# A change to a kernel

A Trainium2 kernel in Tile. Each change is traced through the code before it is run; then its result is given, and at the end why.

## The inputs

From the reference program:

~~~python
D_MODEL = 1024
BATCH = 1
SEQ = 512
DEPTH = 1
CHUNK = 64
Q_BLOCK = 128
GDN_HEADS = 4
GDN_HEAD_DIM = 128
GDN_WIDTH = GDN_HEADS * GDN_HEAD_DIM
GDN_CONV = 4
SB_HEADS = 8
SB_HEAD_DIM = 64
SB_WIDTH = SB_HEADS * SB_HEAD_DIM
SC_GROUPS = 8
SC_WIDTH = 512
SC_CONV = 3
N_BRANCH = 3
BRANCH_WIDTH = 512
D_FF = 4 * D_MODEL
EPS = 1e-6
_SIZES = (3 * GDN_WIDTH,
          GDN_WIDTH,
          GDN_HEADS,
          GDN_HEADS,
          3 * SB_WIDTH,
          SC_WIDTH,
          SC_WIDTH,
          SC_WIDTH,
          N_BRANCH * D_MODEL)
IN_PROJ_WIDTH = sum(_SIZES)
SPLIT_POINTS = tuple(int(s) for s in np.cumsum(_SIZES)[:-1])
DEPTH_2 = 2
N_A_LAYERS = max(1, DEPTH_2 // 2)
N_B_LAYERS = DEPTH_2 - N_A_LAYERS
SSM_GROUP = 16
SSM_GROUPS = D_MODEL // SSM_GROUP
SSM_STATE = 64
STEP_MIN = 1e-3
STEP_MAX = 1e-1
N_HEADS = 16
QK_NOPE_DIM = 64
QK_ROPE_DIM = 32
QK_DIM = QK_NOPE_DIM + QK_ROPE_DIM
V_DIM = 64
Q_LORA_RANK = 384
KV_LORA_RANK = 256
ROPE_THETA = 10000.0
def setup_inputs(seed=0):
    out = dict(first_inputs(seed))
    for name, value in second_inputs(seed + 1).items():
        if name != "x":
            out[name + "_2"] = value
    return out
def setup_inputs(seed=0):
    import zlib
    import numpy as np
    out = dict(_drawn_inputs(seed))
    spreads = {}
    factors = {'gdn_norm_w': 7.394,
     'norm_mix_post': 3.52,
     'norm_ffn_pre': 3.852,
     'norm_ffn_post': 4.439,
     'mix_norm_2': 8.0,
     'ffn_norm_2': 4.333,
     'ssm_lambda_re_2': 64.0,
     'ssm_lambda_im_2': 32.416,
     'ssm_log_step_2': 20.327,
     'ssm_b_re_2': 31.357,
     'ssm_b_im_2': 34.733,
     'ssm_c_re_2': 34.672,
     'ssm_c_im_2': 40.939,
     'kv_in_norm_2': 8.0,
     'mla_kv_a_norm_2': 8.0,
     'mla_k_nope_norm_2': 8.0,
     'mla_k_rope_norm_2': 8.0,
     'mla_q_a_norm_2': 8.0,
     'mla_q_nope_norm_2': 8.0,
     'mla_q_rope_norm_2': 8.0}
    for name, (base, spread) in spreads.items():
        noise = np.random.default_rng([zlib.crc32(name.encode()), seed]).standard_normal(out[name].shape)
        drawn = base * np.exp(spread * noise) if base else spread * noise
        out[name] = jnp.asarray(drawn.astype(out[name].dtype))
    for name, factor in factors.items():
        out[name] = (out[name] * factor).astype(out[name].dtype)
    return out
~~~

## The kernel

This version passes the check below. Parts that the changes do not touch are left out, as marked.

~~~python
import math
from contextlib import ExitStack, contextmanager
import numpy as np
import concourse.bass as bass
import concourse.tile as tile
from concourse import mybir
F32 = mybir.dt.float32
F32R = mybir.dt.float32r
I32 = mybir.dt.int32
ALU = mybir.AluOpType
AF = mybir.ActivationFunctionType
AX = mybir.AxisListType
P = 128
T = 512
D = 1024
KB = D // P
# ... lines 17 to 43 left out
POOL_SPLITS = ("w_gdn",)
# ... lines 45 to 61 left out
class Stream:
    RAW, SUB = 1024, 512
    def __init__(self, kern, name, plan, eng=None, first=RAW):
        self.k, self.name, self.plan, self.eng, self.first = kern, name, plan, eng, first
        self.src = kern.ins[name]
        assert sum(w for w, _ in plan) == self.src.shape[1]
# ... lines 68 to 77 left out
    def next(self):
        k = self.k
        if self.pos >= self.raw_end:
            n, _ = self.ahead(self.RAW if self.pos else self.first, self.src.shape[1])
            self.raw_base, self.raw_end = self.pos, self.pos + n
            self.raw = k.wp.tile([P, n], F32, name="wraw", tag="wraw", bufs=3, padded_shape=[P, self.RAW])
            k.nc.sync.dma_start(out=self.raw, in_=self.src[:, self.pos:self.raw_end])
        if self.pos >= self.end:
            n, blocks = self.ahead(self.SUB, self.raw_end)
            self.base, self.end = self.pos, self.pos + n
            raw = self.raw[:, self.pos - self.raw_base:self.end - self.raw_base]
            self.hi = k.wp.tile([P, n], F32R, name="whi", tag="whi", bufs=4, padded_shape=[P, self.SUB])
            self.lo = k.wp.tile([P, n], F32R, name="wlo", tag="wlo", bufs=4, padded_shape=[P, self.SUB])
            if all(g is None for _, _, g in blocks):
                k.split(self.hi, self.lo, raw, self.eng)
            else:
                for o, w, g in blocks:
                    s = slice(o, o + w)
                    if g is None:
                        k.split(self.hi[:, s], self.lo[:, s], raw[:, s], self.eng)
                    else:
                        k.split_scaled(self.hi[:, s], self.lo[:, s], raw[:, s], g)
        w = self.plan[self.i][0]
        s = slice(self.pos - self.base, self.pos - self.base + w)
        self.pos += w
        self.i += 1
        return self.hi[:, s], self.lo[:, s]
class Kern:
    def __init__(self, ctx, tc, ins, out, dbg=None):
# ... lines 107 to 110 left out
        self.cp = ctx.enter_context(tc.tile_pool(name="cp", bufs=1))
        self.wp = ctx.enter_context(tc.tile_pool(name="wp", bufs=3))
        self.dp = ctx.enter_context(tc.tile_pool(name="dp", bufs=1, space=bass.MemoryType.DRAM))
        self.sp = ctx.enter_context(tc.tile_pool(name="sp", bufs=2))
    GLOBAL = {"h": 16, "x": 8}
    @contextmanager
    def phase(self, name, banks, **slots):
        with self.tc.tile_pool(name=name, bufs=1) as pool, \
                self.tc.tile_pool(name=name + "_ps", bufs=1, space=bass.MemoryType.PSUM) as pp:
            self.pool, self.slots, self.pp, self.banks = pool, slots, pp, banks
            yield
    def slot(self, tag, dt=F32, name=None):
        if tag in self.GLOBAL:
            pool, n = self.cp, self.GLOBAL[tag]
        else:
            pool, n = self.pool, self.slots[tag]
        return pool.tile([P, T], dt, name=name or tag, tag=tag, bufs=n)
    def tmp(self, tag=None, dt=F32, shape=(P, T), bufs=2):
        if tag is None:
            return self.slot(self.ttag, dt)
        return self.sp.tile(list(shape), dt, name=tag, tag=tag, bufs=bufs)
    def ps(self, kind="d"):
        return self.pp.tile([P, T], F32, name="ps_" + kind, tag="ps_" + kind, bufs=self.banks[kind])
    def pieces(self, k, a, b):
        per = T // (a * b)
        t = [self.tmp() for _ in range(-(-k // per))]
# ... lines 137 to 148 left out
    def last_on(self, eng):
        return self.last[eng.engine]
    def pump(self, side, n=1):
        nc = self.nc
        fore = dict(self.last)
        with ExitStack() as ctx:
            for eng in (nc.vector, nc.scalar, nc.tensor, nc.gpsimd):
                if eng.engine in fore:
                    ctx.enter_context(self.tc.issue_after(fore[eng.engine]))
            for _ in range(n):
                next(side, None)
        fore[nc.gpsimd.engine] = self.last[nc.gpsimd.engine]
        self.last = fore
    def tt(self, out, a, b, op, eng=None):
        self.note((eng or self.nc.vector).tensor_tensor(out=out, in0=a, in1=b, op=op))
    def ts(self, out, a, s1, op0, s2=None, op1=None, eng=None):
        kw = {} if op1 is None else {"op1": op1}
        (eng or self.nc.vector).tensor_scalar(out=out, in0=a, scalar1=s1, scalar2=s2, op0=op0, **kw)
    def stt(self, out, a, s, b, op0, op1, eng=None):
        (eng or self.nc.vector).scalar_tensor_tensor(out=out, in0=a, scalar=s, in1=b, op0=op0, op1=op1)
    def act(self, out, a, fn=AF.Copy, **kw):
        self.note(self.nc.scalar.activation(out, a, fn, **kw))
    def split(self, hi, lo, src, eng=None):
        self.act(hi, src)
        self.tt(lo, src, hi.bitcast(F32), ALU.subtract, eng)
    def split_scaled(self, hi, lo, src, scale):
        self.act(hi, src, scale=scale)
        self.stt(lo, src, scale, hi.bitcast(F32), ALU.mult, ALU.subtract)
# ... lines 177 to 183 left out
    def pair_out(self, hi, lo, n, v, p):
# ... lines 185 to 194 left out
        for h in range(2):
            hs = slice(h * 256, h * 256 + 256)
# ... lines 197 to 207 left out
    def stream(self, name, width=P, gain=None, **kw):
        eng = self.nc.gpsimd if name in POOL_SPLITS else None
        n = self.ins[name].shape[1] // width
        return Stream(self, name, [(width, gain and gain(i)) for i in range(n)], eng, **kw)
# ... lines 212 to 220 left out
    def dense_step(self, ps, st, x, k, nk):
        for p in ps:
            wh, wl = st.next()
            self.passes(p[:wh.shape[-1]], [(wh, wl) + tuple(x)], start=(k == 0), stop=(k == nk - 1))
    def dense_into(self, ps, st, xs, start=True, stop=True):
        nk = len(xs)
        for k in range(nk):
            wh, wl = st.next()
# ... lines 229 to 231 left out
    def rsqrt(self, m, shape, tag="", out=None, k=1):
        y = self.tmp("rq_y" + tag, shape=shape)
        a = self.tmp("rq_a" + tag, shape=shape)
        yi = y.bitcast(I32)
        self.ts(yi, m.bitcast(I32), 1, ALU.logical_shift_right, -1, ALU.bitwise_xor)
# ... lines 237 to 246 left out
    def sq_acc(self, acc, src, first, eng=None):
        if first:
            self.act(acc, src, AF.Square)
        else:
            sq = self.tmp()
            self.act(sq, src, AF.Square)
            self.tt(acc, acc, sq, ALU.add, eng)
# ... lines 254 to 270 left out
    def rms_cols(self, accs, offset=None):
# ... lines 272 to 278 left out
        rs = self.cp.tile([P, 4], F32, name="rs_cols", tag="rs_cols", bufs=2)
        return self.rsqrt(m, (P, 4), out=rs, k=32)
    def keep_warm(self, n):
        if n:
            ps = self.ps("d")
            with self.tc.issue_after(self.last_on(self.nc.tensor)):
                for _ in range(n):
                    self.note(self.nc.tensor.matmul(ps[:, 0:P], lhsT=self.ones, rhs=self.ident, start=True, stop=True))
    def spread_ps(self, cols):
        ps = self.ps("s")
        for c in range(4):
            self.note(self.nc.tensor.transpose(ps[:, c * P:(c + 1) * P], cols[:, c:c + 1].to_broadcast([P, P]),
                                               self.ident))
        return ps
    def spread(self, cols):
        out = self.cp.tile([P, T], F32, name="rsb", tag="rsb", bufs=1)
        self.act(out, self.spread_ps(cols))
        return out
    def load_constants(self):
        nc = self.nc
        self.cst = self.cp.tile([P, 5 * P], F32, name="cst")
        self.cols = self.cp.tile([P, NCOLS], F32, name="cols")
        self.rows = self.cp.tile([P, NROWS], F32, name="rows")
        nc.scalar.dma_start(out=self.cols, in_=self.ins["cols"])
        self.ident = self.cst[:, 0:P]
        self.upper = self.cst[:, P:2 * P]
        self.cumneg = self.cst[:, 2 * P:3 * P]
        self.mstrict = self.cst[:, 3 * P:4 * P]
        self.minclT = self.cst[:, 4 * P:5 * P]
        self.ones = self.cp.tile([P, P], F32, name="ones")
# ... lines 309 to 314 stand in the diff
        acc = self.tmp("acc")
        for k in range(KB):
            x.append(self.slot("gp" if k < 6 else "gm", name="xin"))
            nc.scalar.dma_start(out=x[k], in_=self.ins["x"][:, k * T:(k + 1) * T])
        warm = self.ps("s")
        for _ in range(12):
            self.mm(warm[:, 0:P], self.ones, self.ones)
        st = self.gdn_stream = self.stream("w_gdn", first=512)
        ps = self.gdn_first = [self.ps("p") for _ in range(4)]
# ... lines 324 to 333 left out
    def conv_block(self, ps, scale, taps, ntap, out):
# ... lines 335 to 337 left out
        for d in range(1, ntap):
            self.stt(out[:, d:], x[:, :T - d], taps[ntap - 1 - d], out[:, d:], ALU.mult, ALU.add)
    def gdn_project(self):
        tiles = {}
        st, first = self.gdn_stream, self.gdn_first
        for part in "kqv":
            for h in range(4):
                blk = {"q": 0, "k": 4, "v": 8}[part] + h
# ... lines 346 to 349 left out
                self.act(t, c, AF.Silu)
                tiles[part, h] = t
        self.gdn = dict(tiles=tiles)
    def gdn_decay(self):
        ps = self.dense(self.stream("w_ab", 8), self.xs, M=8)
        abT = self.tmp()[:8]
        self.act(abT, ps[:8])
# ... lines 357 to 367 stand in the diff
        self.nc.vector.reciprocal(out=beta, in_=e)
        a = self.tmp("g_a", shape=H)
        self.tt(a, ab[:, :, 0:4], self.row("dt_bias").unsqueeze(1).to_broadcast(list(H)), ALU.add)
        s = self.tmp("g_s", shape=H)
# ... lines 372 to 387 stand in the diff
        self.act(t, x, AF.Abs)
        self.act(t, t, AF.Exp, scale=-1.0)
        self.act(t, t, AF.Ln, bias=1.0)
        self.stt(out, x, 0.0, t, ALU.max, ALU.add)
    def gdn_chunk_prep(self, c):
        nc, G = self.nc, self.gdn
        cs = slice(c * P, (c + 1) * P)
        H4 = [P, 4, P]
        v3 = lambda t: t.rearrange("p (h n) -> p h n", h=4)
        bc = lambda t: t[:, c, :].unsqueeze(2).to_broadcast(H4)
        def tok(part):
            ps = self.ps("p")
            for h in range(4):
                nc.tensor.transpose(ps[:, h * P:(h + 1) * P], G["tiles"][part, h][:, cs], self.ident)
# ... lines 402 to 408 left out
        for h in range(4):
            self.mm(pG[:, h * P:(h + 1) * P], G["g"][:, c, h:h + 1].to_broadcast([P, P]), self.upper)
        t1 = self.slot("gp", name="t1")
        self.tt(v3(t1), v3(pG), bc(G["G"]), ALU.subtract)
        eGb = self.slot("gp", name="eGb")
        self.act(eGb, pG, AF.Exp)
        gl = self.tmp("gl", shape=(P, 4), bufs=4)
        nc.vector.tensor_copy(out=gl, in_=v3(eGb)[:, :, P - 1])
        kdf = self.tmp("kdf", shape=(P, 4))
        self.act(kdf, v3(t1)[:, :, P - 1], AF.Exp)
        dA = self.slot("gp", name="dA")
        self.tt(v3(dA), v3(t1), self.mstrict.unsqueeze(1).to_broadcast(H4), ALU.add)
        self.act(dA, dA, AF.Exp, scale=-1.0)
        self.tt(v3(dA), v3(dA), bc(G["beta"]), ALU.mult)
        dT = self.slot("gl", name="dT")
        self.tt(v3(dT), v3(t1), self.minclT.unsqueeze(1).to_broadcast(H4), ALU.add)
# ... lines 425 to 434 left out
        rc = lambda i: y[:, 4 * i:4 * i + 4].unsqueeze(2).to_broadcast(H4)
# ... lines 436 to 440 left out
        self.tt(v3(kd), v3(kt), kdf.unsqueeze(2).to_broadcast(H4), ALU.mult, nc.gpsimd)
# ... lines 442 to 448 left out
        self.tt(v3(vb), v3(tok("v")), bc(G["beta"]), ALU.mult)
        pa, pq = self.ps("p"), self.ps("p")
        for h in range(4):
            hs = slice(h * P, (h + 1) * P)
# ... lines 453 to 457 left out
        I4 = self.ident.unsqueeze(1).to_broadcast(H4)
        I2 = self.ident.unsqueeze(1).to_broadcast([P, 2, P])
        v2 = lambda t: t.rearrange("p (h n) -> p h n", h=2)
        mk = lambda l: self.lmask[l - 1].unsqueeze(1).to_broadcast(H4)
        L = self.slot("gm", name="L")
        self.tt(v3(L), v3(A), mk(1), ALU.mult, nc.gpsimd)
        self.tt(v3(L), I4, v3(L), ALU.subtract)
        R = self.slot("gm", name="R")
        self.nc.vector.transpose(out=R, in_=L)
        for l in range(2, N_LEVELS + 1):
# ... lines 468 to 472 left out
            half = [slice(g * 2 * P, g * 2 * P + 2 * P) for g in range(2)]
            def product(a, b, g):
                ps = self.ps("p")[:, 0:2 * P]
                for h in range(2):
                    hs = slice((2 * g + h) * P, (2 * g + h + 1) * P)
                    self.mm(ps[:, h * P:h * P + P], a[:, hs], b[:, hs])
                return ps
            for g, c_ in enumerate(half):
                self.tt(v2(E[:, c_]), I2, v2(product(Al, R, g)), ALU.subtract)
# ... lines 482 to 489 left out
        return dict(kT=kT, kd=kd, qd=qd, vb=vb, aq=aq, R=R, gl=gl)
    def gdn_chunk_step(self, c, w, S):
        nc, G = self.nc, self.gdn
        H4 = [P, 4, P]
        v3 = lambda t: t.rearrange("p (h n) -> p h n", h=4)
        hs = [slice(h * P, (h + 1) * P) for h in range(4)]
        if S is not None:
# ... lines 497 to 500 left out
            self.tt(v3(X), v3(pk), G["beg"][:, c, :].unsqueeze(2).to_broadcast(H4), ALU.mult)
            self.tt(X, w["vb"], X, ALU.subtract)
# ... lines 503 to 510 left out
        if c < 3:
# ... lines 512 to 517 left out
            else:
                Sg = self.slot("gs", name="Sg")
                self.tt(v3(Sg), v3(S), w["gl"].unsqueeze(2).to_broadcast(H4), ALU.mult, nc.gpsimd)
# ... lines 521 to 533 left out
        self.tt(v3(on), v3(po), ro.unsqueeze(2).to_broadcast(H4), ALU.mult)
# ... lines 535 to 537 left out
        cs = slice(c * P, (c + 1) * P)
        for h in range(4):
            self.stt(self.ya[h][:, cs], pt[:, hs[h]], self.col("gdn_norm"), self.sgate[h][:, cs],
# ... lines 541 to 552 left out
    def gdn_core(self):
        lm = [self.slot("x", name="lmask") for _ in range(2)]
        for i in range(2):
            n = min(4, N_LEVELS - 4 * i) * P
            self.nc.scalar.dma_start(out=lm[i][:, 0:n], in_=self.ins["lmask"][:, i * T:i * T + n])
        self.lmask = [lm[i // 4][:, (i % 4) * P:(i % 4 + 1) * P] for i in range(N_LEVELS)]
        self.ya = [self.slot("y", name="ya") for _ in range(4)]
# ... lines 560 to 564 left out
    def short_conv(self):
        st = self.stream("w_sc")
        self.yc = []
        rsb2 = self.cp.tile([P, T], F32, name="rsb2", tag="rsb2", bufs=1)
# ... lines 569 to 581 left out
    def gates(self):
        st = self.stream("w_gates")
        self.gsc = [self.dp.tile([P, T], F32, name=f"gsc{i}") for i in range(24)]
        for i in range(24):
# ... lines 586 to 589 left out
            yield
    def stick_breaking(self, side):
        nc = self.nc
        cn = self.cp.tile([P, 2 * P], F32R, name="cumr")
# ... lines 594 to 613 left out
        self.yb = [(self.slot("x", F32R, name="ybh"), self.slot("x", F32R, name="ybl")) for _ in range(4)]
# ... lines 615 to 621 left out
        next(side)
        with self.tc.issue_after(pre):
            self.sb_units(stages, st, qk, V, side)
    def sb_units(self, stages, st, qk, V, side):
        n = len(stages)
        live = {}
        for i in range(n + 2):
            next(side, None)
            if i % 3 == 1:
                next(side, None)
# ... lines 632 to 638 left out
            if 2 <= i and i % 2:
                m, _, u = stages[i - 2]
                self.sb_out(m, u, V, (live.pop(i - 3), live.pop(i - 2)))
        for _ in side:
            pass
    def sb_qk(self, st):
        H = (slice(0, 64), slice(64, 128))
# ... lines 646 to 654 left out
        for h, r in enumerate(H):
            o = H[1 - h]
# ... lines 657 to 659 left out
            self.tt(q[o], t[0][r], q[r].bitcast(F32), ALU.subtract)
            for d in (r, o):
                self.act(kh[d], t[1][r])
            for d in (r, o):
                self.tt(kl[d], t[1][r], kh[r].bitcast(F32), ALU.subtract)
# ... lines 665 to 669 left out
    def sb_scores(self, par, u, qk):
        q, kh, kl = qk[par]
        tq = slice(u * 256, u * 256 + 256)
        nb = u + 1
        z = [self.ps("p") for _ in range(nb)]
        for i in range(2 * nb):
            ks = slice(i * P, (i + 1) * P)
# ... lines 677 to 730 left out
    def merge(self):
# ... lines 732 to 738 left out
        after = self.last_on(self.nc.scalar)
# ... lines 740 to 759 left out
        for k in range(KB):
            self.nc.scalar.dma_start(out=old[k], in_=self.ins["x"][:, k * T:(k + 1) * T])
# ... lines 762 to 770 left out
    def post_norm(self, wo, accs, gain, old, gain_next, keep=True, offset=None, warm=(0, 0)):
# ... lines 772 to 775 left out
        rsb = self.cp.tile([P, T], F32, name="rsb", tag="rsb", bufs=1)
# ... lines 777 to 810 left out
    def ffn_relu2(self, x, hs, gain_post, gain_next, side):
# ... lines 812 to 815 left out
        offset = self.cp.tile([P, 4], F32, name="rs2", tag="rs2", bufs=1)
        self.stt(offset, self.rms_sums, EPS / D, self.rms_sums, ALU.mult, ALU.mult)
        accs = []
        part = [self.slot("part") for _ in range(KB)]
        NQ = FF1_PARTS
        for qt in range(NQ):
            f = self.inter(32 // NQ)
            for j in range(32 // NQ):
                ps = first.pop(0) if first else self.dense(s1, hs)
                r = self.tmp()
                self.act(r, ps, AF.Relu)
# ... lines 827 to 833 stand in the diff
                    self.act(part[m], ps)
                else:
                    self.tt(part[m], ps, part[m], ALU.add)
                self.pump(side)
                if qt == NQ - 1:
                    self.sq_accs(accs, part[m], m)
        for _ in side:
            pass
        return self.post_norm(part, accs, gain_post, x, gain_next, offset=offset, warm=(10, 8))
    def ffn_swiglu(self, layer, x, gain, last=False):
# ... lines 844 to 847 left out
        for half in range(2):
# ... lines 849 to 859 left out
            for m in range(KB):
                ps = self.dense(s2, f)
                if last and half == 1:
                    o = self.tmp()
                    self.tt(o, ps, x[m], ALU.add)
                    self.nc.sync.dma_start(out=self.out[:, m * T:(m + 1) * T], in_=o)
                else:
                    self.tt(x[m], ps, x[m], ALU.add)
        return x
    def small(self, n=1):
        if self.sm_left < n:
            self.sm_tile = self.slot("sy", name="small")
            self.sm_left = 16
        o = (16 - self.sm_left) * 32
        self.sm_left -= n
        return self.sm_tile[:, o:o + 32 * n]
    def cmul(self, out_r, out_i, ar, ai, br, bi, t1, t2, eng=None, conj=False):
        eng = eng or self.nc.vector
        self.tt(out_r, ar, br, ALU.mult, eng)
        self.tt(t1, ai, bi, ALU.mult, eng)
        self.tt(out_r, out_r, t1, ALU.add if conj else ALU.subtract, eng)
# ... lines 881 to 890 stand in the diff
        self.stt(r, n, -0.693359375, xc, ALU.mult, ALU.add)
        self.stt(r, n, 2.12194440e-4, r, ALU.mult, ALU.add)
        self.ts(q, r, 1.0 / math.factorial(8), ALU.mult)
        for i in range(7, 0, -1):
            self.stt(q, q, 1.0 / math.factorial(i), r, ALU.add, ALU.mult)
        self.ts(q, q, 1.0, ALU.add)
# ... lines 897 to 904 stand in the diff
    def sincos(self, sin, cos, phi, k):
        M = 12582912.0
        self.ts(k, phi, 1.0 / (2.0 * math.pi), ALU.mult, M, ALU.add)
        self.ts(k, k, M, ALU.subtract)
        for c in TWO_PI:
            self.stt(phi, k, -c, phi, ALU.mult, ALU.add)
        self.ts(phi, phi, 3.1415925, ALU.min, -3.1415925, ALU.max)
# ... lines 912 to 915 left out
    def s5_prepare(self):
        nc = self.nc
        self.sm_left = 0
        yield
        par = self.cp.tile([P, 4 * 32], F32, name="s5par")
        nc.scalar.dma_start(out=par, in_=self.ins["s5par"])
        lr, li, ls, self.s5d = (par[:, i * 32:(i + 1) * 32] for i in range(4))
        self.rho = self.cp.tile([P, 32], F32, name="rho")
        pw = self.cp.tile([P, 2 * 32], F32, name="s5pw")
# ... lines 925 to 934 stand in the diff
        phi, kk, sn, cs = ph[0][:, 0:256], ph[0][:, 256:], ph[1][:, 0:256], ph[1][:, 256:]
        self.tt(phi[:, 0:32], li, step, ALU.mult)
        for j in range(1, 8):
            self.ts(phi[:, j * 32:(j + 1) * 32], phi[:, 0:32], float(2 ** (j + 1)), ALU.mult)
        self.sincos(sn, cs, phi, kk)
        self.tt(ar, dec, cs[:, 0:32], ALU.mult)
        self.tt(ai, dec, sn[:, 0:32], ALU.mult)
        yield
        den, fr, fi, am, rd = (self.small() for _ in range(5))
        self.tt(den, lr, lr, ALU.mult)
        self.tt(t1, li, li, ALU.mult)
        self.tt(den, den, t1, ALU.add)
        nc.vector.reciprocal(out=rd, in_=den)
        self.ts(am, ar, -1.0, ALU.add)
        self.tt(fr, am, lr, ALU.mult)
        self.tt(t1, ai, li, ALU.mult)
        self.tt(fr, fr, t1, ALU.add)
        self.tt(fr, fr, rd, ALU.mult)
        self.tt(fi, ai, lr, ALU.mult)
        self.tt(t1, am, li, ALU.mult)
        self.tt(fi, fi, t1, ALU.subtract)
        self.tt(fi, fi, rd, ALU.mult)
        self.s5m = [self.dp.tile([P, 7 * T], F32, name=f"s5m{b}") for b in range(8)]
        self.s5z4 = [[self.slot("sz") for _ in range(7)]]
        for zb in self.s5z4:
# ... lines 960 to 1010 stand in the diff
            zv = z.rearrange("p (a s h k) -> p a s h k", a=4, s=4, h=2)
# ... lines 1012 to 1024 stand in the diff
            for a in range(4):
                nc.tensor.transpose(pt[:, a * P:(a + 1) * P], Z[part][:, a * P:(a + 1) * P], self.ident)
# ... lines 1027 to 1033 stand in the diff
            for part in range(2):
                self.mm(pk[:, cs_], CZ[part][:, cs_], Z[part][:, cs_], start=(part == 0), stop=(part == 1))
        lt = zb[4]
        lv = lt.rearrange("p (a n) -> p a n", a=4)
        pv = pk.rearrange("p (a n) -> p a n", a=4)
        for i in range(4):
            r = slice(32 * i, 32 * i + 32)
            self.act(lv[r, :, 0:32 * (i + 1)], pv[r, :, (3 - i) * 32:])
        yield
        pl = self.ps("p")
        for a in range(4):
            nc.tensor.transpose(pl[:, a * P:(a + 1) * P], lt[:, a * P:(a + 1) * P], self.ident)
        L = self.slot("so", name="s5L")
        for a in range(4):
            g = m * 4 + a
# ... lines 1049 to 1073 stand in the diff
        self.ones0 = self.pool.tile([P, P], F32, name="ones0", tag="ones0", bufs=1)
        self.nc.gpsimd.memset(self.ones0, 1.0)
        self.nc.gpsimd.memset(self.ones0[:, 0:1], 0.0)
        self.s5u = [self.dp.tile([P, T], F32, name=f"s5u{m}") for m in range(KB)]
        self.s5z = [self.dp.tile([P, T], F32, name=f"s5z{m}") for m in range(KB)]
        U, z = [], []
        w = {}
# ... lines 1081 to 1126 left out
    def s5_matrices(self, m, tag, js):
        mats = [self.slot(tag) for j in js]
        for t, j in zip(mats, js):
            self.nc.scalar.dma_start(out=t, in_=self.s5m[m][:, j * T:(j + 1) * T])
        return mats
    def s5_scan(self, m, U):
        nc = self.nc
        A = [slice(a * P, (a + 1) * P) for a in range(4)]
        (BR, BI), (ER, EI) = self.s5_matrices(m, "matB", (1, 2)), self.s5_matrices(m, "matE", (5, 6))
        pr, pi = self.ps("p"), self.ps("p")
        for a in A:
            self.mm(pr[:, a], BR[:, a], U[:, a])
        for a in A:
            self.mm(pi[:, a], BI[:, a], U[:, a])
        br, bi, t1, t2 = (self.slot("sa", name=n) for n in ("s5br", "s5bi", "s5t1", "s5t2"))
        self.tt(br, pr, ER, ALU.mult)
        self.tt(t1, pi, EI, ALU.mult)
        self.tt(br, br, t1, ALU.add, nc.gpsimd)
        self.tt(bi, pi, ER, ALU.mult)
        self.tt(t2, pr, EI, ALU.mult)
        self.tt(bi, bi, t2, ALU.subtract, nc.gpsimd)
# ... lines 1148 to 1151 left out
        for o, i_ in ((sr, br), (si, bi)):
            nc.vector.tensor_tensor_scan(out=o, data0=rho, data1=i_, initial=0.0, op0=ALU.mult, op1=ALU.add)
        return ER, EI, sr, si
    def s5_states(self, ER, EI, sr, si):
        nc = self.nc
        v4 = lambda t: t.rearrange("p (a c) -> p a c", a=4)
        Xr, Xi, t1, t2 = (self.slot("sx", name=n) for n in ("s5Xr", "s5Xi", "s5t1", "s5t2"))
# ... lines 1159 to 1164 left out
        self.tt(f(t1), f(EI), f(si), ALU.mult)
        self.tt(g(Xr), g(Xr), f(t1), ALU.subtract, nc.gpsimd)
        self.tt(g(Xi), f(ER), f(si), ALU.mult)
        self.tt(f(t2), f(EI), f(sr), ALU.mult)
        self.tt(g(Xi), g(Xi), f(t2), ALU.add, nc.gpsimd)
        return Xr, Xi
    def s5_out(self, m, U, Xr, Xi):
        nc = self.nc
        v4 = lambda t: t.rearrange("p (a c) -> p a c", a=4)
        A = [slice(a * P, (a + 1) * P) for a in range(4)]
        L, CR, CI = self.s5_matrices(m, "matC", (0, 3, 4))
        py = self.ps("s")
# ... lines 1177 to 1188 left out
    def rope_tables(self):
        nc = self.nc
        sh = [P, 4, 16]
        posi = self.tmp("m_posi", dt=I32, shape=(P, 4))
# ... lines 1193 to 1196 left out
        self.tt(w[0], pos.unsqueeze(2).to_broadcast(sh), self.row("inv_freq").unsqueeze(1).to_broadcast(sh), ALU.mult)
        self.sincos(w[1], w[2], w[0], w[3])
        tabs = {}
        for nm in ("q", "k"):
            g = self.row(nm + "_rope")
            t = self.cp.tile([P, 4, 4, 16], F32, name="rope_" + nm)
            for i, (src, half) in enumerate(((w[2], 0), (w[1], 1), (w[1], 0), (w[2], 1))):
                gb = g[:, half * 16:half * 16 + 16].unsqueeze(1).to_broadcast(sh)
# ... lines 1205 to 1207 left out
    def rope(self, out, x, tab, sh):
        n = math.prod(sh[1:])
        t = [self.tmp() for _ in range(-(-n // 128))]
        names = "abcd"[:len(sh) - 1]
        dims = {c: s for c, s in zip(names, sh[1:])}
        per = T // n
        t = [t[i // per][:, i % per * n:(i % per + 1) * n].rearrange(
            f"p ({' '.join(names)}) -> p {' '.join(names)}", **dims) for i in range(4)]
# ... lines 1216 to 1220 left out
        self.tt(out[..., 0:16], t[0], t[1], ALU.subtract)
# ... lines 1222 to 1232 left out
    def latent_scale(self, accs, sizes, name):
# ... lines 1234 to 1242 left out
        out = self.cp.tile([P, 2, n, 4], F32, name="ls_" + name)
        yv = y.rearrange("p (i c) -> p i c", i=n)
        self.tt(out[:, 0], yv, self.rs.unsqueeze(1).to_broadcast([P, n, 4]), ALU.mult)
        self.tt(out[:, 1], out[:, 0], out[:, 0], ALU.mult)
        return [(out[:, 0, i], out[:, 1, i]) for i in range(n)]
    def mla(self, x):
        nc = self.nc
        tabs = self.rope_tables()
        wide = self.cp.tile([P, T], F32, name="rsb2", tag="rsb2", bufs=1)
# ... lines 1252 to 1254 left out
        st = Stream(self, "w_mla_a", [(w, self.col("kv_in", k)) for k in range(KB) for w in widths]
                    + [(P, self.col("mix1", k)) for _ in range(3) for k in range(KB)])
        first = self.dense_group(st, hs, "ddp")
        self.rs = self.rms_cols([self.pre_acc])
        self.rs2 = self.cp.tile([P, 4], F32, name="rs2", tag="rs2", bufs=1)
# ... lines 1260 to 1272 left out
        self.tt(krt, pt[:, 0:P].rearrange("p (c n) -> p c n", c=4), r[1][0].unsqueeze(2).to_broadcast(s3), ALU.mult)
        krope = self.cp.tile(s3, F32, name="krope")
        self.rope(krope, krt, lambda i: tabs["k"][:, i], [P, 4, 16])
        sa = st
        plans = dict(k=[(256, None)] * 2, q=[(384, None)] * 3, o=[(P, None)] * 16)
        plans["v"] = plans["k"]
        st = Stream(self, "w_heads", [b for part in HEADS_ORDER for b in plans[part[0]]], nc.gpsimd)
        heads = [{} for _ in range(4)]
        copy_k = lambda x: nc.gpsimd.tensor_copy(out=x, in_=krope.unsqueeze(2).to_broadcast([P, 4, 4, 32]))
        tab_q = lambda i: tabs["q"][:, i].unsqueeze(2).to_broadcast([P, 4, 4, 16])
        make = dict(k=lambda t: self.mla_tokens(t, st, lat["kv"], 64, copy_k),
# ... lines 1284 to 1286 left out
        def more(n):
            for part in (next(order) for _ in range(n)):
                g = int(part[1])
                if part[0] == "o":
                    yield from self.mla_wo(outs[g], st, x)
                else:
                    t = heads[g][part[0]] = []
                    yield from make[part[0]](t)
                    yield
        for _ in more(MLA_EARLY):
            pass
        lat["q"] = self.mla_latent([self.dense(sa, hs, kind="z") for _ in range(3)], "q_a")
        lat["q"] = (lat["q"][0], self.latent_scale((lat["q"][1],), (3 * P,), "q")[0])
        for _ in more(MLA_FIRST - MLA_EARLY):
# ... lines 1301 to 1304 left out
        for n in range(32 + MLA_AHEAD):
            if n < 32:
                g, l, u = units[n]
                if n % 8 == 0:
                    parts = (6 - MLA_FIRST, 4, 4, 1)[g]
                    total = sum(MLA_PIECES[p[0]] for p in HEADS_ORDER[done:done + parts])
                    done, side, taken = done + parts, more(parts), 0
# ... lines 1312 to 1322 left out
            if n < 24 or n >= 24 + MLA_AHEAD:
                for _ in range(round(total * MLA_PACE[n % 8]) - taken):
                    next(side, None)
                taken = max(taken, round(total * MLA_PACE[n % 8]))
        for _ in more(1):
            pass
        return x
    def mla_wo(self, os_, st, x):
        for m in range(KB):
            ps = self.dense(st, os_)
            self.tt(x[m], ps, x[m], ALU.add)
            yield
    def token_major(self, st, lat, width):
        w = [st.next() for _ in lat]
        per = T // width
        for c in range(4):
            if c % per == 0:
                ps = self.ps("d")
            cs = slice(c * P, (c + 1) * P)
            o = ps[:, c % per * width:(c % per + 1) * width]
            self.passes(o, [(lat[i][0][:, cs], lat[i][1][:, cs]) + w[i] for i in range(len(lat))])
            yield c, o
    def mla_tokens(self, head, st, latent, nq, rot):
        nc = self.nc
        cl, (r, r2) = latent
        tok = self.pool.tile([P, 4, 4, 96], F32, name="tok", tag="tok", bufs=4)
        parts = [(0, 64)] if nq == 64 else [(0, 64), (64, 96)]
        n = len(parts)
        sh = [P, n, 4, 4]
        ssq = self.tmp(f"m_ssq{n}", shape=sh)
        for c, ps in self.token_major(st, cl, 4 * nq):
# ... lines 1354 to 1359 left out
            yield
        m = self.tmp(f"hs_m{n}", shape=sh)
        for i, (lo, hi) in enumerate(parts):
            self.stt(m[:, i], ssq[:, i], 1.0 / (hi - lo), r2.unsqueeze(2).to_broadcast([P, 4, 4]), ALU.mult, ALU.mult)
        self.ts(m, m, EPS, ALU.add)
        y = self.rsqrt(m.rearrange("p i c h -> p (i c h)"), (P, 16 * n), f"h{n}")
        s = self.tmp(f"hs_s{n}", shape=sh)
        yv = y.rearrange("p (i c h) -> p i c h", i=n, c=4)
        for i in range(n):
            self.tt(s[:, i], yv[:, i], r.unsqueeze(2).to_broadcast([P, 4, 4]), ALU.mult)
        yield
        scaled = lambda i, w: s[:, i].unsqueeze(3).to_broadcast([P, 4, 4, w])
# ... lines 1372 to 1375 left out
        yield
# ... lines 1377 to 1379 left out
    def mla_values(self, head, st, latent):
        cl, (r, r2) = latent
        for c, ps in self.token_major(st, cl, 256):
            head.append(self.slot("v", F32R, name="v"))
            self.value_split(head[c], ps, r[:, c:c + 1])
            yield
    def mla_qk(self, l, q, k):
        qk = []
        for src, gcol in ((q, "qk_q"), (k, "qk_k")):
# ... lines 1389 to 1394 left out
            self.stt(lo, pt[:96], gc, hi.bitcast(F32), ALU.mult, ALU.subtract)
# ... lines 1396 to 1400 left out
    def mla_probs(self, u, qk, wide):
        nc = self.nc
        (qh, ql), (kh, kl) = qk
        sc = 1.0 / math.sqrt(96)
        nb = u + 1
        z = [self.ps("z") for _ in range(nb)]
        p = [self.slot("mp") for _ in range(nb)]
        mx = self.tmp("a_mx", shape=(P, 2), bufs=4)
        sm = self.tmp("a_sm", shape=(P, 2), bufs=4)
        cols = []
        for a, (b, c0) in enumerate(self.mla_place(u)):
# ... lines 1412 to 1414 left out
            ts_ = slice(i * P, (i + 1) * P)
            self.passes(z[b][:, c0:c0 + N], [(qh[:, ts_], ql[:, ts_], kh[:, 0:N], kl[:, 0:N])])
            cs = slice(c0, c0 + n)
            cols.append((b, cs))
            if a == 0:
                nc.gpsimd.memset(p[b][:, c0 + n:c0 + n + P], 0.0)
            nc.vector.tensor_tensor_reduce(out=p[b][:, cs], in0=z[b][:, cs], in1=wide[:, 4 * P - n:], scale=1.0,
                                           scalar=-3e38, op0=ALU.add, op1=ALU.max, accum_out=mx[:, a:a + 1])
        self.ts(mx, mx, -sc, ALU.mult)
        for a, (b, cs) in enumerate(cols):
            self.act(p[b][:, cs], p[b][:, cs], AF.Exp, scale=sc, bias=mx[:, a:a + 1], accum_out=sm[:, a:a + 1])
        nc.vector.reciprocal(out=sm, in_=sm)
        for a, (b, cs) in enumerate(cols):
            self.ts(p[b][:, cs], p[b][:, cs], sm[:, a:a + 1], ALU.mult, eng=nc.gpsimd if a else None)
        return p
    def mla_turn(self, u, p):
        place = self.mla_place(u)
        hl = []
        for b in range(u + 1):
            pt = self.ps("p")
            for j in (2 * b, 2 * b + 1):
                for a, (bi, c0) in enumerate(place):
                    oo = j % 2 * 256 + a * P
                    self.nc.tensor.transpose(pt[:, oo:oo + P], p[bi][:, c0 + j * P:c0 + (j + 1) * P], self.ident)
# ... lines 1439 to 1447 left out
    def dump_blocks(self, name, tiles):
        if name in self.dbg:
            for h, tl in enumerate(tiles):
# ... lines 1451 to 1454 left out
                self.nc.sync.dma_start(out=self.dbg[name][:, h * T:(h + 1) * T], in_=tl)
    def build(self):
        self.load_constants()
        with self.phase("mix", dict(d=3, p=4, s=1), qkv=12, gl=12, gp=6, gm=6, gs=5, y=8, t=4, tg=1):
# ... lines 1459 to 1468 left out
            self.mark("sb")
            self.stick_breaking(self.gates())
            self.dump_blocks("ya", self.ya)
            self.dump_blocks("yb", self.yb)
            self.dump_blocks("yc", self.yc)
            self.mark("merge")
            wo, accs, old = self.merge()
# ... lines 1476 to 1482 stand in the diff
        with self.phase("s5", dict(d=4, p=3, s=1), ut=4, U=5, matB=4, matE=6, matC=6, sa=6, sb=4, sx=7, rf=2, zz=6, t=4):
            self.mark("s5")
            x = self.s5_layer(x, hs)
            self.dump_blocks("x3", x)
        with self.phase("ffn2", dict(d=6, s=2), f=22, t=8):
            self.mark("ffn2")
            x = self.ffn_swiglu(0, x, "ffn0")
            self.dump_blocks("x4", x)
        with self.phase("mla", dict(d=2, z=2, p=3, s=1), c=10, v=8, os=4, mp=7, pt=8, tm=3, t=3):
# ... lines 1492 to 1497 stand in the diff
def lay(w):
    k, m = w.shape
    return w.reshape(k // P, P, m // P, P).transpose(1, 2, 0, 3)
def first_group(w, n):
    return np.concatenate([w[:, :n].transpose(0, 2, 1, 3).reshape(P, -1), w[:, n:].reshape(P, -1)], 1)
def host_arrays(inp):
    f = np.float32
# ... lines 1505 to 1507 left out
    A["x"] = x.T.reshape(KB, P, T).transpose(1, 0, 2).reshape(P, KB * T)
# ... lines 1509 to 1534 left out
    pairs = lambda t: t.reshape(32, 2, 64, -1).transpose(1, 2, 0, 3).reshape(P, -1)
    ls = np.repeat(sq["ssm_log_step_2"][0][:, None], 64, 1)
    d = sq["ssm_d_2"][0].reshape(32, 32)
    A["s5par"] = np.concatenate([pairs(sq["ssm_lambda_re_2"][0]), pairs(sq["ssm_lambda_im_2"][0]), pairs(ls),
                                 np.tile(d.T, (4, 1))], 1)
    A["s5b"] = np.concatenate([pairs(sq["ssm_b_re_2"][0]), pairs(sq["ssm_b_im_2"][0])], 1)
    tr = lambda t: pairs(t.transpose(0, 2, 1))
# ... lines 1542 to 1551 left out
    parts = dict(k=kvb[:, 0], v=kvb[:, 1], q=qb, o=wo)
    parts = [parts[part[0]][int(part[1])] for part in HEADS_ORDER]
    A["w_heads"] = np.concatenate(parts, 1)
    A["pos"] = sq["positions_2"][0].reshape(4, P).T
# ... lines 1556 to 1560 left out
    vec = lambda v: v.reshape(-1, P).T
# ... lines 1562 to 1568 left out
    put("ffn1", vec(sq["ffn_norm_2"][1]))
# ... lines 1570 to 1590 left out
def kernel(**inputs):
# ... lines 1592 to 1597 left out
    out = nc.dram_tensor("out", (P, KB * T), F32, kind="ExternalOutput").ap()
# ... lines 1599 to 1601 left out
    got = r.results[0]["out"].reshape(P, KB, T)
    return np.ascontiguousarray(got.transpose(2, 1, 0).reshape(1, T, D))
~~~

## The check

Each version is built for the chip and then run in the instruction-level simulator with its race detector on. The run must end, and the outputs must be finite and agree with the reference within bounds. A version can fail by a data race, a semaphore race, a deadlock, NaN or inf, wrong values, a read of memory that it has not written, or a refusal by the build. The simulator fills memory that was never written with NaN and refuses most reads of bytes that still belong to an earlier tile. Tile gives a tile its slot at its first write; tiles of one tag take their slots in the order in which the code first writes them, while other ready work may be reordered; a deadlock over slots is found when the kernel is built.

## Change 1, to the kernel above

~~~diff
--- before.py
+++ after.py
@@ -309,6 +309,16 @@
         nc.vector.memset(self.ones, 1.0)
         warm = self.cp.tile([P, 1], F32, name="warm")
         self.act(warm, self.ones[:, 0:1])
+        self.pad(self.cp, 112)
+        self.slot("h")
+        for _ in range(2):
+            self.cp.tile([P, 4], F32, name="rs_cols", tag="rs_cols", bufs=2)
+        self.gdn_small = {n: self.cp.tile([P, 4, w], F32, name=n) for n, w in
+                          (("ab", 8), ("beta", 4), ("gdecay", 4), ("gcum", 4), ("beg", 4))}
+        self.pad(self.cp, 16)
+    def pad(self, pool, n):
+        self.pads = getattr(self, "pads", 0) + 1
+        pool.tile([P, n], F32, name=f"pad{self.pads}", bufs=1)
     def first_norm(self):
         nc = self.nc
         self.xs, x = [], []
@@ -357,11 +367,11 @@
         pt = self.ps("s")
         for c in range(4):
             self.nc.tensor.transpose(pt[:, c * 8:(c + 1) * 8], abT[:, c * P:(c + 1) * P], self.ident[:8, :8])
-        ab = self.cp.tile([P, 4, 8], F32, name="ab")
+        ab = self.gdn_small["ab"]
         self.tt(ab, pt[:, 0:32].rearrange("p (c h) -> p c h", c=4),
                 self.rs.unsqueeze(2).to_broadcast([P, 4, 8]), ALU.mult)
         H = (P, 4, 4)
-        beta = self.cp.tile(list(H), F32, name="beta")
+        beta = self.gdn_small["beta"]
         e = self.tmp("g_e", shape=H)
         self.act(e, ab[:, :, 4:8], AF.Exp, scale=-1.0)
         self.ts(e, e, 1.0, ALU.add)
@@ -372,16 +382,16 @@
         self.softplus(s, a, self.tmp("g_t", shape=H))
         ea = self.tmp("g_ea", shape=(P, 4))
         self.act(ea, self.row("a_log"), AF.Exp)
-        g = self.cp.tile(list(H), F32, name="gdecay")
+        g = self.gdn_small["gdecay"]
         self.tt(g, s, ea.unsqueeze(1).to_broadcast(list(H)), ALU.mult)
         self.ts(g, g, -1.0, ALU.mult)
         pg = self.ps("s")
         self.mm(pg[:, 0:16], self.upper, g.rearrange("p c h -> p (c h)"))
-        G = self.cp.tile(list(H), F32, name="gcum")
+        G = self.gdn_small["gcum"]
         self.act(G.rearrange("p c h -> p (c h)"), pg[:, 0:16])
         eG = self.tmp("eG", shape=H)
         self.act(eG, G, AF.Exp)
-        beg = self.cp.tile(list(H), F32, name="beg")
+        beg = self.gdn_small["beg"]
         self.tt(beg, beta, eG, ALU.mult)
         self.gdn.update(beta=beta, g=g, G=G, beg=beg)
     def softplus(self, out, x, t):
@@ -827,7 +837,7 @@
                 self.stt(r, ps, 0.0, r, ALU.max, ALU.mult)
                 self.split(f[j][0], f[j][1], r)
                 if qt or j > 2:
-                    self.pump(side, 2 if j % 4 == 3 else 1)
+                    self.pump(side)
             for m in range(KB):
                 ps = self.dense(s2, f)
                 if qt == 0:
@@ -881,10 +891,14 @@
         self.tt(out_i, ar, bi, ALU.mult, eng)
         self.tt(t2, ai, br, ALU.mult, eng)
         self.tt(out_i, out_i, t2, ALU.subtract if conj else ALU.add, eng)
-    def exp_exact(self, out, x):
-        n, r, q, e = (self.small() for _ in range(4))
+    def cmul2(self, out, a, fr, fi, t1, t2):
+        self.tt(t1, a, fr, ALU.mult)
+        self.tt(t2, a, fi, ALU.mult)
+        self.tt(out[:, 0], t1[:, 0], t2[:, 1], ALU.subtract)
+        self.tt(out[:, 1], t1[:, 1], t2[:, 0], ALU.add)
+    def exp_exact(self, out, x, scratch):
+        n, r, q, e, xc, *two = scratch
         M = 12582912.0
-        xc = self.small()
         self.ts(xc, x, 100.0, ALU.min, -115.0, ALU.max)
         self.ts(n, xc, 1.0 / math.log(2.0), ALU.mult, M, ALU.add)
         self.ts(n, n, M, ALU.subtract)
@@ -897,8 +911,8 @@
         self.ts(e, n, 0.5, ALU.mult, M, ALU.add)
         self.ts(e, e, M, ALU.subtract)
         self.tt(n, n, e, ALU.subtract)
-        for h in (e, n):
-            i = self.small().bitcast(I32)
+        for h, t in zip((e, n), two):
+            i = t.bitcast(I32)
             self.ts(i, h, 127.0, ALU.add, 8388608.0, ALU.mult)
             self.tt(q, q, i.bitcast(F32), ALU.mult)
         self.nc.vector.tensor_copy(out=out, in_=q)
@@ -925,10 +939,11 @@
         ph = [self.slot("sy", name="s5ph") for _ in range(2)]
         ar, ai = pw[:, 0:32], pw[:, 32:64]
         step, dec, t1, t2 = (self.small() for _ in range(4))
-        self.exp_exact(step, ls)
+        scratch = [self.small() for _ in range(7)]
+        self.exp_exact(step, ls, scratch)
         yield
         self.tt(t1, lr, step, ALU.mult)
-        self.exp_exact(dec, t1)
+        self.exp_exact(dec, t1, scratch)
         self.tt(t1, dec, dec, ALU.mult)
         self.tt(self.rho, t1, t1, ALU.mult)
         yield
@@ -960,51 +975,63 @@
             for z in zb:
                 nc.gpsimd.memset(z, 0.0)
         yield
+        eb = self.pool.tile([P, 2 * T], F32, name="s5eb", tag="s5eb", bufs=1)
+        self.s5eb = eb.rearrange("p (x a c) -> p x a c", x=2, a=32)
+        nc.gpsimd.memset(self.s5eb[:, 0, :, 0:1], 1.0)
+        nc.gpsimd.memset(self.s5eb[:, 1, :, 0:1], 0.0)
+        for k in range(4):
+            self.s5_double(self.s5eb, k, slice(0, 32), sn, cs)
+            if k:
+                yield
         for hf in range(2):
             yield from self.s5_half(hf, fr, fi, ar, ai, sn, cs)
+    def s5_scratch(self, *dims):
+        n = 2 * math.prod(dims)
+        names = "abc"[:len(dims)]
+        return [self.slot("sy", name="s5t")[:, 0:n].rearrange(
+            f"p (x {' '.join(names)}) -> p x {' '.join(names)}", x=2, **dict(zip(names, dims))) for _ in range(2)]
+    def s5_double(self, e, k, pairs, sn, cs):
+        n, w = 1 << k, pairs.stop - pairs.start
+        o = (k + 1) * 32 + pairs.start
+        fac = [q[:, o:o + w].unsqueeze(1).unsqueeze(3).to_broadcast([P, 2, w, n]) for q in (cs, sn)]
+        self.cmul2(e[:, :, :, n:2 * n], e[:, :, :, 0:n], *fac, *self.s5_scratch(w, n))
     def s5_half(self, hf, fr, fi, ar, ai, sn, cs):
         nc = self.nc
         NP, K = 16, 16
         ps_ = slice(hf * NP, (hf + 1) * NP)
         W = NP * K
-        sh = [P, NP, K]
-        v = lambda t: t.rearrange("p (a k) -> p a k", k=K)
-        b3 = lambda t: t[:, ps_].unsqueeze(2).to_broadcast(sh)
-        tb, tc_ = ([v(t[:, 0:W]), v(t[:, W:2 * W])] for t in (self.slot("sy", name="s5t") for _ in range(2)))
+        v = lambda t: t.rearrange("p (x a k) -> p x a k", x=2, k=K)
+        b3 = lambda t: t[:, ps_].unsqueeze(1).unsqueeze(3).to_broadcast([P, 2, NP, K])
         raw = [self.slot("sy", name="s5raw") for _ in range(2)]
         for r, nm in zip(raw, ("s5b", "s5c")):
             for q in range(2):
                 nc.scalar.dma_start(out=r[:, q * W:(q + 1) * W],
                                     in_=self.ins[nm][:, q * 512 + hf * W:q * 512 + (hf + 1) * W])
-        br, bi = v(raw[0][:, 0:W]), v(raw[0][:, W:])
-        cr, ci = v(raw[1][:, 0:W]), v(raw[1][:, W:])
-        big = lambda: self.pool.tile([P, 4 * W], F32, name="s5pw", tag="s5pw", bufs=4)
-        Br, Bi, Cr, Ci = big(), big(), big(), big()
-        pw = lambda t, n: v(t[:, n * W:(n + 1) * W])
+        B, C = (self.pool.tile([P, 8 * W], F32, name="s5pw", tag="s5pw", bufs=2) for _ in range(2))
+        pw = lambda t, n: v(t[:, 2 * n * W:2 * (n + 1) * W])
         yield
-        self.cmul(pw(Br, 3), pw(Bi, 3), b3(fr), b3(fi), br, bi, *tb)
+        self.cmul2(pw(B, 3), v(raw[0]), b3(fr), b3(fi), *self.s5_scratch(NP, K))
         yield
         for n in (2, 1, 0):
-            self.cmul(pw(Br, n), pw(Bi, n), b3(ar), b3(ai), pw(Br, n + 1), pw(Bi, n + 1), *tb)
+            self.cmul2(pw(B, n), pw(B, n + 1), b3(ar), b3(ai), *self.s5_scratch(NP, K))
             yield
         def c_powers():
-            prev = cr, ci
+            prev = v(raw[1])
             for n in range(4):
-                self.cmul(pw(Cr, n), pw(Ci, n), b3(ar), b3(ai), prev[0], prev[1], *tc_, nc.gpsimd)
-                prev = pw(Cr, n), pw(Ci, n)
+                self.cmul2(pw(C, n), prev, b3(ar), b3(ai), *self.s5_scratch(NP, K))
+                prev = pw(C, n)
                 yield
         c_pw = c_powers()
         for b in range(4):
-            for _ in self.s5_block(hf * 4 + b, b, Br, Bi, Cr, Ci, cr, ci, sn, cs):
+            for _ in self.s5_block(hf * 4 + b, b, B, C, v(raw[1]), sn, cs):
                 if b == 0:
                     next(c_pw, None)
                 yield
-    def s5_block(self, m, b, Br, Bi, Cr, Ci, cr, ci, sn, cs):
+    def s5_block(self, m, b, B, C, c0, sn, cs):
         nc = self.nc
-        W = 256
         pr = slice(b * 4, b * 4 + 4)
         dst = self.s5m[m]
-        pw4 = lambda t: t.rearrange("p (s a k) -> p a s k", s=4, k=16)[:, pr]
+        pw4 = lambda t, part: t.rearrange("p (s x a k) -> p x a s k", s=4, x=2, k=16)[:, part, pr]
         rep = lambda t: t[:, pr].unsqueeze(2).to_broadcast([P, 4, 4, 16])
         zb = self.s5z4[0]
         def expand(z, src, neg):
@@ -1012,13 +1039,17 @@
             for h in range(2):
                 r = slice(64 * h, 64 * h + 64)
                 self.act(zv[r, :, :, h, :], src[r], scale=-1.0 if neg else 1.0)
-        Z = zb[0:2]
+        Z, CZ = zb[0:2], zb[2:4]
         for part in range(2):
-            expand(Z[part], pw4((Br, Bi)[part]), False)
+            expand(Z[part], pw4(B, part), False)
+        et = self.pool.tile([P, 2 * T], F32, name="s5e", tag="s5e", bufs=1)
+        e = et.rearrange("p (x a c) -> p x a c", x=2, a=4)
+        nc.vector.tensor_copy(out=e[:, :, :, 0:16], in_=self.s5eb[:, :, m * 4:m * 4 + 4])
+        self.s5_double(e, 4, slice(m * 4, m * 4 + 4), sn, cs)
         yield
-        CZ = zb[2:4]
         for part in range(2):
-            expand(CZ[part], rep((cr, ci)[part]), part == 1)
+            expand(CZ[part], rep(c0[:, part]), part == 1)
+        self.s5_double(e, 5, slice(m * 4, m * 4 + 4), sn, cs)
         yield
         for part in range(2):
             pt = self.ps("p")
@@ -1027,7 +1058,6 @@
             o = self.slot("so", name="s5o")
             self.act(o, pt)
             nc.sync.dma_start(out=dst[:, (1 + part) * T:(2 + part) * T], in_=o)
-        yield
         pk = self.ps("p")
         for a in range(4):
             cs_ = slice(a * P, (a + 1) * P)
@@ -1049,25 +1079,13 @@
             self.stt(L[:, a * P:(a + 1) * P], self.ident, self.s5d[:, g:g + 1], pl[:, a * P:(a + 1) * P],
                      ALU.mult, ALU.add)
         nc.sync.dma_start(out=dst[:, 0:T], in_=L)
-        yield
         for part in range(2):
             z = zb[5 + part]
-            expand(z, pw4((Cr, Ci)[part]), part == 1)
+            expand(z, pw4(C, part), part == 1)
             nc.sync.dma_start(out=dst[:, (3 + part) * T:(4 + part) * T], in_=z)
-        e = [self.slot("so", name="s5e") for _ in range(2)]
-        ev = [t.rearrange("p (a c) -> p a c", a=4) for t in e]
-        nc.gpsimd.memset(ev[0][:, :, 0:1], 1.0)
-        nc.gpsimd.memset(ev[1][:, :, 0:1], 0.0)
-        tt_ = self.slot("so", name="s5et")
-        tv = tt_.rearrange("p (a c) -> p a c", a=4)
-        for k in range(7):
-            n = 1 << k
-            o = (k + 1) * 32 + m * 4
-            fac = [q[:, o:o + 4].unsqueeze(2).to_broadcast([P, 4, n]) for q in (cs, sn)]
-            self.cmul(ev[0][:, :, n:2 * n], ev[1][:, :, n:2 * n], ev[0][:, :, 0:n], ev[1][:, :, 0:n],
-                      fac[0], fac[1], tv[:, :, 0:n], tv[:, :, n:2 * n])
-        for part in range(2):
-            nc.sync.dma_start(out=dst[:, (5 + part) * T:(6 + part) * T], in_=e[part])
+        yield
+        self.s5_double(e, 6, slice(m * 4, m * 4 + 4), sn, cs)
+        nc.sync.dma_start(out=dst[:, 5 * T:7 * T], in_=et)
         yield
     def s5_layer(self, x, hs):
         st = self.stream("w_s5in")
@@ -1476,7 +1494,7 @@
             self.mark("post0")
             x, hs = self.post_norm(wo, accs, "norm_mix_post", old, "norm_ffn_pre", keep=False, warm=(10, 8))
             self.dump_blocks("x1", x)
-        with self.phase("ffn1", dict(d=4, p=2, s=2), f=16, part=8, t=3, sy=8, sz=7, so=3):
+        with self.phase("ffn1", dict(d=4, p=2, s=2), f=16, part=8, t=3, sy=7, sz=7, so=2):
             self.mark("ffn1")
             x, hs = self.ffn_relu2(x, hs, "norm_ffn_post", "mix0", self.s5_prepare())
             self.dump_blocks("x2", x)
@@ -1492,6 +1510,7 @@
             self.mark("mla")
             x = self.mla(x)
             self.dump_blocks("x5", x)
+            self.pad(self.sp, 16)
         with self.phase("ffn3", dict(d=6, s=2), f=22, t=8):
             self.mark("ffn3")
             self.ffn_swiglu(1, x, "ffn1", last=True)
~~~

### Trace

1. The hunks, in the diff's order.
- `load_constants`: pads, one `self.slot("h")`, two `rs_cols` tiles, the `gdn_small` tiles; helper `pad`.
- `gdn_decay`: `ab`, `beta`, `gdecay`, `gcum`, `beg` come from `gdn_small` with the old shapes.
- `ffn_relu2`: one side step per `pump` in place of sometimes two.
- `cmul2` added; `exp_exact` takes seven scratch slices.
- `s5_prepare`: shared scratch, a new `s5eb` tile [P, 1024], doublings k=0..3 for all 32 pairs.
- `s5_half`: B and C as two `s5pw` tiles of 8W, scratch drawn from `sy`, `c_powers` moved to the vector engine.
- `s5_block`: new signature, tile `s5e`, doublings k=4,5,6 spread over the block, two `yield` lines removed, one moved.
- `ffn1` phase: `sy` 8 to 7, `so` 3 to 2. A pad is added at the end of the mla phase.

2. Do the never-written tiles take slots? `self.slot("h")`, the two `rs_cols` tiles and the pads are never written, and a slot is given at first write. None is read either, so they hold no slot against a later tile. The `gdn_small` widths are 8 and 4, equal to the old shapes, and each is written in `gdn_decay` before its reads (`self.tt(ab, ...)`, `self.tt(beg, beta, eG, ...)`). For `beta` the writer is `reciprocal(out=beta, in_=e)`. This hunk is harmless.

3. Does the small scratch fit and hold its values? `step, dec, t1, t2` take 4, `scratch` takes 7, `den, fr, fi, am, rd` take 5: 16 in all, which is exactly one `small` tile. `exp_exact` unpacks `n, r, q, e, xc, *two`, so `two` has 2 entries. The second call overwrites `scratch` only after `tensor_copy(out=out, in_=q)` of the first, a dependency Tile tracks. `x` is `t1`, outside the scratch. Closed.

4. Can `sy=7` deadlock? Live together in a half: `ph[1]` (sn, cs), the small tile (fr, fi), `raw[0]`, `raw[1]`, two `s5t`: 6. `ph[0]` is last read in `sincos` and released. Each `s5t` pair ends with its `cmul2`. In half 1 the new raw tiles need 2 slots, and half 0's `raw[1]` is last read in block 3's `expand(CZ...)`, traced earlier. 7 slots suffice.

5. `so=2`: per block two `s5o` and one `s5L`, each written, sent by DMA and then dead. The third waits for the first one's DMA, which needs nothing later. No cycle. `s5e` with one buffer: the next block's copy waits for `dma_start(out=dst[:, 5 * T:7 * T], in_=et)`, also earlier in the code.

6. Shapes of `s5_double`. For k=0, w=32, n=1, scratch 2·32·1=64. For k=3, n=8, scratch 512, which fills T. `eb` viewed as x=2, a=32 has c=16, and k=3 writes 8:16, so all 16 columns exist. In a block, `et` as x=2, a=4 has c=128; the copy fills 0:16, k=4 writes 16:32, k=5 writes 32:64, k=6 writes 64:128 with scratch 2·4·64=512. Factor offset `o = (k + 1) * 32 + pairs.start`: k=6 gives at most 224 + 28 = 252, and its four columns end at 256. Reads 0:n and writes n:2n do not overlap. Operands have three free dimensions. The output columns 5T:7T get x=0 then x=1, the old order.

7. Is the arithmetic of `cmul2` right? `t1=a·fr`, `t2=a·fi`; the real part is `t1[:,0]-t2[:,1]` = ar·fr − ai·fi, the imaginary part is `t1[:,1]+t2[:,0]` = ai·fr + ar·fi. This agrees with `cmul`. With W=256, `pw(t, n)` covers 512n to 512n+512 in a tile of 2048, and `pw4` splits it as s=4, x=2, a=16, k=16, consistent with that layout. For B, n=3 is written first, then 2, 1, 0, all before the first block. B is complete when `pw4(B, part)` reads it.

8. Is C complete when `pw4(C, part)` reads it? C is written only by `c_powers`, one power per `next(c_pw, None)`, and that call happens once for each `yield` that `s5_block` makes at b=0. The yields of the new block are walked here:
- Z expand, `s5eb` copy, double 4, then `yield`: first next, n=0 written.
- CZ expand, double 5, then `yield`: second next, n=1 written.
- transposes and the two `s5o`; the `yield` after them is removed.
- `pk` matmuls, the `lv` copies, then `yield`: third next, n=2 written.
- `pl`, `L`, its DMA; the `yield` after it is removed.
- `expand(z, pw4(C, part), part == 1)` for part 0 and 1.
- `yield`: fourth next, n=3 written, columns 1536:2048.
The old block had five yields before this expand, so all four powers existed. Now there are three.

9. Does the expand really touch n=3? `pw4` keeps the whole s dimension, `[:, part, pr]` fixes only x and a, and `expand` passes `src[r]` to `self.act` over all four s. The read therefore includes s=3, columns 1536:2048, pairs 0 to 3, for both parts. In half 0, block 0, nothing has written these bytes of the C tile.

10. Could another line or the scheduler supply the write first? The lines between `def s5_block` and its end all stand in print or in the diff, and no further `yield` precedes the expand. `pump` decides how many side steps run at a time; the order inside the generator stays. Tile builds dependencies from traced order, so the later write of n=3 is held behind this read rather than ahead of it. The same happens in half 1, block 0, where C is a fresh tile. Blocks 1 to 3 see a full C.

11. What does the read meet? The C tile of half 0 has a slot from its n=0 write, but columns 1536:2048 were not written under it. They are either never-written memory (NaN) or bytes left by an earlier tile, which the simulator refuses. If taken as numbers, `z` would go to `s5m[0]` as the CR and CI matrices and spoil the outputs later.

12. Remaining places, briefly. `s5pw` totals 2·8 KiB against the old 4·4 KiB, equal. `s5eb` and `s5e` add 8 KiB, while `sy` and `so` each lose 2 KiB; the pool total cannot be formed from the printed lines. The `pump` change only delays the side, and `for _ in side: pass` drains it.

13. Weighing. The slot counts, the shapes and the complex product hold up. The certain fault on every schedule is the read of C's fourth power before its write in block 0 of each half, caused by the two removed yields. The forecast is a read of bytes the tile never wrote; NaN in a result would be only its consequence. A space refusal stays a lesser possibility.

Verdict before the run: it reads memory that it has not written, or goes out of bounds (chance of passing: 3 in 100).

### Result

The version read memory that it had not written, or went out of bounds.

~~~text
RuntimeError: Attempt to read data for sbuf tensor s5pw_6747 (id: 1255) accessed memory that's potentially conflicting with
  - sg_5525 (line 127, 
~~~

## Trying a fix

Steps 8 to 10 of the trace found this fault. `s5pw_6747` fits the C tile, whose columns 1536:2048 lack a write; `sg_5525` is an earlier tile made at line 127, the return of `slot`. The message is cut there. C needs one more `next` before its expand; taking it ahead of the block loop keeps the change's step count.

~~~diff
--- before.py
+++ after.py
@@ -1023,4 +1023,5 @@
                 yield
         c_pw = c_powers()
+        next(c_pw)
         for b in range(4):
             for _ in self.s5_block(hf * 4 + b, b, B, C, v(raw[1]), sn, cs):
~~~

One power is written before block 0 and three more at its first three yields, so all four exist when `pw4(C, part)` is read, in both halves. Later `next(c_pw, None)` calls do nothing. The scratch pair of the first power only moves ahead of the block's doubling 4; six of seven `sy` slots remain the peak. The run built, so space holds. A race or value fault that the stopped run hid is the remaining risk. Chance of passing: 86 in 100.

The patched version passed the check.

The pass confirms that the early `next(c_pw)` cures the fault: no check is loosened and the same arithmetic is kept. The patched version was not run on a chip. What it gives up is some of the even spreading, since the powers n=0 and n=1 now fall in the step of block 0's Z expansion. By the count of yields, the removed `yield` after `L`'s DMA could be restored instead.

## Why change 1 failed

A part that a second generator produces exists only once that generator has been advanced past it, and Tile takes its dependencies from the traced order, so a read traced before its write gets no wait for it. The old block's five yields before the read protected these lines.

By the code a chip is harmed too (not run): the fourth power, computed after the read, never reaches block 0's `z`, so old bytes go into `s5m`.

The trace in hindsight. The forecast of the failing run was right, and the patched version bears it out. Steps 8 and 9 decided it.

One count in step 1 is false: "two `yield` lines removed, one moved". In `s5_block` the diff removes two and adds one, after the DMAs of `z`, so six yields become five. Step 8 lists the first four of the new five correctly and leaves out the last, which comes after the expand.

Step 11 left open "never-written memory (NaN) or bytes left by an earlier tile"; the message settles it as the latter. Step 12 left the space total open; the build got as far as simulation, so space was not refused. The claim in step 10 that half 1 has the same gap was not tested: the failing run stopped at its first fault, and the patched version advances C early in both halves.

To carry over. When `yield` lines are removed from or added to a generator whose caller advances a second, producing generator once per yield, recount the yields before each read of the produced tile against the number of parts that the read spans.
